# A change to a kernel

A Trainium2 kernel in Tile for eight cores. Each change is traced through the code before it is run; then its result is given, and at the end why.

## The reference

~~~python
import jax, jax.numpy as jnp
from jax import lax
import numpy as np
D_MODEL = 1024
BATCH = 1
SEQ = 512
DEPTH = 1
CHUNK = 64
Q_BLOCK = 128
GLA_HEADS = 4
GLA_DK = 64
GLA_DV = 128
GLA_LOWRANK = 16
GLA_TAU = 16.0
FOX_HEADS = 8
FOX_HD = 64
D_FF = 2816
CONV_W = 3
EPS = 1e-6
GLA_WIDTH = GLA_HEADS * GLA_DV
FOX_WIDTH = FOX_HEADS * FOX_HD
IN_SPLITS = (GLA_HEADS * GLA_DK, GLA_HEADS * GLA_DK, GLA_WIDTH, GLA_WIDTH, GLA_LOWRANK,
             FOX_WIDTH, FOX_WIDTH, FOX_WIDTH, FOX_HEADS, D_MODEL, D_MODEL)
IN_COLS = sum(IN_SPLITS)
IN_OFFSETS = tuple(int(v) for v in np.cumsum(IN_SPLITS)[:-1])
kernel_name = 'hybrid_gla_fox_convffn_block'
def rmsnorm(x, g):
    xf = x.astype(jnp.float32)
    y = xf * lax.rsqrt(jnp.mean(xf * xf, axis=-1, keepdims=True) + EPS)
    return (y * g.astype(jnp.float32)).astype(x.dtype)
def gla_chunked(q, k, v, log_a):
    B, S, H, dk = q.shape
    dv = v.shape[-1]
    n = S // CHUNK
    def blocks(t):
        return t.astype(jnp.float32).reshape(B, n, CHUNK, H, t.shape[-1]).transpose(0, 3, 1, 2, 4)
    qc, kc, vc, la = blocks(q), blocks(k), blocks(v), blocks(log_a)
    b = jnp.cumsum(la, axis=3)
    q_e = qc * jnp.exp(b)
    k_e = kc * jnp.exp(-b)
    causal = jnp.tril(jnp.ones((CHUNK, CHUNK), dtype=bool))
    scores = jnp.where(causal, jnp.einsum('bhnld,bhnmd->bhnlm', q_e, k_e), 0.0)
    o_intra = jnp.einsum('bhnlm,bhnmv->bhnlv', scores, vc)
    b_last = b[:, :, :, -1:, :]
    chunk_kv = jnp.einsum('bhnld,bhnlv->bhndv', kc * jnp.exp(b_last - b), vc)
    decay = jnp.exp(b_last[:, :, :, 0, :])
    def step(state, inp):
        dec, kv = inp
        return dec[..., None] * state + kv, state
    _, prev = lax.scan(step, jnp.zeros((B, H, dk, dv), jnp.float32),
                       (jnp.moveaxis(decay, 2, 0), jnp.moveaxis(chunk_kv, 2, 0)))
    prev = jnp.moveaxis(prev, 0, 2)
    o = o_intra + jnp.einsum('bhnld,bhndv->bhnlv', q_e, prev)
    return o.transpose(0, 2, 3, 1, 4).reshape(B, S, H, dv).astype(v.dtype)
def fox_attention(q, k, v, log_f):
    B, S, H, d = q.shape
    scale = d ** -0.5
    qh, kh, vh = (t.transpose(0, 2, 1, 3) for t in (q, k, v))
    c = jnp.cumsum(log_f.astype(jnp.float32), axis=1).transpose(0, 2, 1)
    outs = []
    for i in range(S // Q_BLOCK):
        lo, hi = i * Q_BLOCK, (i + 1) * Q_BLOCK
        logits = jnp.einsum('bhqd,bhkd->bhqk', qh[:, :, lo:hi], kh[:, :, :hi]).astype(jnp.float32) * scale
        logits = logits + c[:, :, lo:hi, None] - c[:, :, None, :hi]
        mask = jnp.arange(hi)[None, :] <= jnp.arange(lo, hi)[:, None]
        p = jax.nn.softmax(jnp.where(mask, logits, -jnp.inf), axis=-1)
        outs.append(jnp.einsum('bhqk,bhkd->bhqd', p.astype(v.dtype), vh[:, :, :hi]))
    return jnp.concatenate(outs, axis=2).transpose(0, 2, 1, 3)
def causal_dwconv(u, w, bias):
    S = u.shape[1]
    up = jnp.pad(u, ((0, 0), (CONV_W - 1, 0), (0, 0)))
    out = bias
    for j in range(CONV_W):
        out = out + w[j] * up[:, j:j + S]
    return out
def hybrid_layer(x, norm_mix_g, w_in, gla_alpha_w2, gla_alpha_b, gla_out_norm_g,
                 fox_forget_b, fox_q_norm_g, fox_k_norm_g, gate_b, w_gla_branch,
                 w_fox_branch, w_out, norm_ffn_g, w_up, conv_w, conv_b, w_down):
    B, S, _ = x.shape
    h = rmsnorm(x, norm_mix_g)
    gq, gk, gv, gr, glr, fq, fk, fv, ff, g_gla, g_fox = jnp.split(h @ w_in, IN_OFFSETS, axis=-1)
    log_a = jax.nn.log_sigmoid(glr @ gla_alpha_w2 + gla_alpha_b) / GLA_TAU
    o_gla = gla_chunked(gq.reshape(B, S, GLA_HEADS, GLA_DK) * (GLA_DK ** -0.5),
                        gk.reshape(B, S, GLA_HEADS, GLA_DK),
                        gv.reshape(B, S, GLA_HEADS, GLA_DV),
                        log_a.reshape(B, S, GLA_HEADS, GLA_DK))
    o_gla = rmsnorm(o_gla, gla_out_norm_g.reshape(GLA_HEADS, GLA_DV)).reshape(B, S, GLA_WIDTH) * jax.nn.silu(gr)
    fqh = rmsnorm(fq.reshape(B, S, FOX_HEADS, FOX_HD), fox_q_norm_g)
    fkh = rmsnorm(fk.reshape(B, S, FOX_HEADS, FOX_HD), fox_k_norm_g)
    log_f = jax.nn.log_sigmoid(ff + fox_forget_b)
    o_fox = fox_attention(fqh, fkh, fv.reshape(B, S, FOX_HEADS, FOX_HD), log_f).reshape(B, S, FOX_WIDTH)
    y = jax.nn.sigmoid(g_gla + gate_b[0]) * (o_gla @ w_gla_branch) \
        + jax.nn.sigmoid(g_fox + gate_b[1]) * (o_fox @ w_fox_branch)
    x = x + y @ w_out
    a, val = jnp.split(rmsnorm(x, norm_ffn_g) @ w_up, 2, axis=-1)
    a = causal_dwconv(a, conv_w, conv_b)
    return x + (jax.nn.gelu(a) * val) @ w_down
def setup_float32(seed: int = 0) -> dict:
    key = jax.random.key(0)
    ks = jax.random.split(key, 20)
    L = DEPTH
    nrm = jax.random.normal
    return {
        'x': nrm(ks[0], (BATCH, SEQ, D_MODEL), jnp.float32),
        'norm_mix_g': 1.0 + 0.02 * nrm(ks[1], (L, D_MODEL), jnp.float32),
        'w_in': nrm(ks[2], (L, D_MODEL, IN_COLS), jnp.float32) * D_MODEL ** -0.5,
        'gla_alpha_w2': nrm(ks[3], (L, GLA_LOWRANK, GLA_HEADS * GLA_DK), jnp.float32) * GLA_LOWRANK ** -0.5,
        'gla_alpha_b': 0.1 * nrm(ks[4], (L, GLA_HEADS * GLA_DK), jnp.float32),
        'gla_out_norm_g': 1.0 + 0.02 * nrm(ks[5], (L, GLA_WIDTH), jnp.float32),
        'fox_forget_b': 3.0 + nrm(ks[6], (L, FOX_HEADS), jnp.float32),
        'fox_q_norm_g': 1.0 + 0.02 * nrm(ks[7], (L, FOX_HD), jnp.float32),
        'fox_k_norm_g': 1.0 + 0.02 * nrm(ks[8], (L, FOX_HD), jnp.float32),
        'gate_b': 0.1 * nrm(ks[9], (L, 2, D_MODEL), jnp.float32),
        'w_gla_branch': nrm(ks[10], (L, GLA_WIDTH, D_MODEL), jnp.float32) * GLA_WIDTH ** -0.5,
        'w_fox_branch': nrm(ks[11], (L, FOX_WIDTH, D_MODEL), jnp.float32) * FOX_WIDTH ** -0.5,
        'w_out': nrm(ks[12], (L, D_MODEL, D_MODEL), jnp.float32) * D_MODEL ** -0.5,
        'norm_ffn_g': 1.0 + 0.02 * nrm(ks[13], (L, D_MODEL), jnp.float32),
        'w_up': nrm(ks[14], (L, D_MODEL, 2 * D_FF), jnp.float32) * D_MODEL ** -0.5,
        'conv_w': nrm(ks[15], (L, CONV_W, D_FF), jnp.float32) * CONV_W ** -0.5,
        'conv_b': 0.02 * nrm(ks[16], (L, D_FF), jnp.float32),
        'w_down': nrm(ks[17], (L, D_FF, D_MODEL), jnp.float32) * D_FF ** -0.5,
        'norm_final_g': 1.0 + 0.02 * nrm(ks[18], (D_MODEL,), jnp.float32),
    }
def reference_float32(x, norm_mix_g, w_in, gla_alpha_w2, gla_alpha_b, gla_out_norm_g,
              fox_forget_b, fox_q_norm_g, fox_k_norm_g, gate_b, w_gla_branch,
              w_fox_branch, w_out, norm_ffn_g, w_up, conv_w, conv_b, w_down, norm_final_g):
    for l in range(DEPTH):
        x = hybrid_layer(x, norm_mix_g[l], w_in[l], gla_alpha_w2[l], gla_alpha_b[l], gla_out_norm_g[l],
                         fox_forget_b[l], fox_q_norm_g[l], fox_k_norm_g[l], gate_b[l], w_gla_branch[l],
                         w_fox_branch[l], w_out[l], norm_ffn_g[l], w_up[l], conv_w[l], conv_b[l], w_down[l])
    return rmsnorm(x, norm_final_g)
_drawn_inputs = setup_float32
def setup_float32(seed=0):
    import zlib
    import numpy as np
    out = dict(_drawn_inputs(seed))
    spreads = {}
    factors = {'norm_mix_g': 3.38,
     'gla_alpha_b': 3.805,
     'gla_out_norm_g': 8.0,
     'fox_q_norm_g': 8.0,
     'fox_k_norm_g': 8.0,
     'gate_b': 3.737,
     'norm_ffn_g': 11.284,
     'conv_b': 16.702,
     'norm_final_g': 8.444}
    for name, (base, spread) in spreads.items():
        noise = np.random.default_rng([zlib.crc32(name.encode()), seed]).standard_normal(out[name].shape)
        drawn = base * np.exp(spread * noise) if base else spread * noise
        out[name] = __import__('jax').numpy.asarray(drawn.astype(out[name].dtype))
    for name, factor in factors.items():
        out[name] = (out[name] * factor).astype(out[name].dtype)
    return out
def setup_inputs():
    return {k: jnp.asarray(v).astype(jnp.bfloat16) for k, v in setup_float32(0).items()}
def reference(**inputs):
    out = reference_float32(**{k: v.astype(jnp.float32) for k, v in inputs.items()})
    return jax.tree.map(lambda v: v.astype(jnp.bfloat16), out)
~~~

## The kernel

This version passes the check below.

~~~python
import numpy as np
from concourse import bass, mybir
from concourse.libnrt import CoreAddress, get_dma_mask_from_physical, logical_to_physical_core_id
from concourse.masks import make_identity
FP = mybir.dt.float32
BF = mybir.dt.bfloat16
U8 = mybir.dt.uint8
AF = mybir.ActivationFunctionType
ALU = mybir.AluOpType
ENG = mybir.EngineType
GROUPS = [list(range(8))]
ALL8 = ("core_a", "core_b", "hbm")
PAIRS = ("core_a", "core_b")
EPS = 1e-6
FT = (128, 128, 96)
def input_shard_spec():
    return {
        "x": (None, ALL8, None),
        "gla_alpha_w2": (None, None, PAIRS),
        "gla_alpha_b": (None, PAIRS),
        "gla_out_norm_g": (None, PAIRS),
        "fox_forget_b": (None, ALL8),
        "conv_w": (None, None, ALL8),
        "conv_b": (None, ALL8),
    }
def kernel(tc, ins, outs):
    nc = tc.nc
    out = outs[0]
    act = nc.scalar.activation
    vec = nc.vector
    pool = nc.gpsimd
    mm = nc.tensor.matmul
    ld = nc.sync.dma_start
    la = nc.scalar.dma_start
    with (
        tc.sbuf_pool(name="sb", bufs=1) as sb,
        tc.psum_pool(name="ps", bufs=8) as pp,
        tc.manual_schedule(engines={ENG.PE, ENG.SP, ENG.Pool, ENG.DVE, ENG.Activation}),
    ):
        def T(name, shape, dt=BF):
            return sb.tile(shape, dt, name=name)
        def F32(cols=512, parts=128):
            t = sb.tile([128, 512], FP, name="f32", tag="f32", bufs=11)
            return t[:parts, 0:cols]
        def PS(shape=(128, 512), dt=FP):
            return pp.tile(list(shape), dt, name="bank", tag="bank")
        evx = T("evx", [128, 2, 4, 8, 64])
        evgate = [T(f"evgate{i}", [128, 8, 64]) for i in range(2)]
        evg = T("evg", [128, 8, 64])
        evs = T("evs", [64, 8, 128])
        evf = T("evf", [128, 8, 64])
        evh = T("evh", [128, 4, 8, 2, 64])
        evhg = T("evhg", [128, 8, 512])
        evr = T("evr", [128, 8, 64], FP)
        evu = [T(f"evu{i}", [128, 8, 128]) for i in range(3)]
        fin = T("fin", [128, 8, 518], mybir.dt.uint16)
        outst = T("outst", [128, 4, 2, 512])
        wrm = T("wrm", [128, 512])
        vec.memset(wrm[:], 1.0)
        xsl = T("xsl", [64, 1024])
        ld(out=xsl[:], in_=ins["x"][0])
        nc.scalar.preload_act_table_set("abs_reciprocal_sqrt_and_small")
        cg = T("cg", [8, 128])
        la(out=cg[:], in_=ins["norm_mix_g"].rearrange("o (k p) -> (o k) p", p=128))
        wi = ins["w_in"][0].rearrange("(k p) c -> p k c", p=128)
        wff = T("wff", [128, 8, 81])
        la(out=wff[:, :, 65:81], in_=wi[:, :, 1536:1552])
        ident = T("ident", [128, 128])
        make_identity(nc, ident[:])
        w2d = T("w2d", [17, 64])
        pid = nc.sync.partition_id()
        hp = pid // 2
        def wload(dst, off, n):
            return ld(out=dst, in_=wi[:, :, bass.ds(off, n)])
        col = lambda a: a.rearrange("o p -> p o")
        wgv = T("wgv", [128, 8, 128])
        wgqk = T("wgqk", [128, 8, 128])
        wfqk = T("wfqk", [128, 8, 128])
        wgr = T("wgr", [128, 8, 128])
        wgt = T("wgt", [128, 8, 256])
        c1 = T("c1", [128, 3])
        cgate = T("cgate", [128, 2])
        c2 = T("c2", [12, 128])
        c2a = T("c2a", [8, 128])
        pmask = T("pmask", [128, 3], FP)
        par = np.zeros((2, 128, 3), np.float32)
        par[0, 0:64, 0] = 1.0
        par[1, 64:128, 0] = 1.0
        par[0, :, 1] = 1.0
        par[1, :, 2] = 1.0
        ptab = nc.inline_tensor(par, name="parity")
        wload(wfqk[:, :, 0:64], pid * 64 + 1552, 64)
        wload(wfqk[:, :, 64:128], pid * 64 + 2064, 64)
        wload(wff[:, :, 1:65], pid * 64 + 2576, 64)
        wload(wff[:, :, 0:1], pid + 3088, 1)
        wfb = T("wfb", [128, 4, 1024])
        wgb = T("wgb", [128, 4, 1024])
        wo = T("wo", [128, 8, 1024])
        vec.memset(c2[:], 0.0)
        wu = T("wu", [128, 8, 2, 352])
        def load_rest(first):
            gated(wload(wgqk[:, :, 0:64], hp * 64, 64), first)
            wload(wgqk[:, :, 64:128], hp * 64 + 256, 64)
            wload(wgv[:], hp * 128 + 512, 128)
            ld(out=pmask[:], in_=ptab[bass.ds(pid % 2, 1), :, :].rearrange("o p f -> (o p) f"))
            wload(wgr[:], hp * 128 + 1024, 128)
            ld(out=cgate[:], in_=ins["gate_b"][0].rearrange("g c -> (g c)")[bass.ds(pid * 256, 256)].rearrange("(i p) -> p i", p=128))
            wload(wgt[:], pid * 256 + 3096, 256)
            ld(out=c2a[:], in_=ins["norm_ffn_g"].rearrange("o (k p) -> (o k) p", p=128))
            ld(out=wfb[:], in_=ins["w_fox_branch"][0].rearrange("(k p) c -> p k c", p=128))
            load_wgb(0)
            load_wgb(1)
            load_wo(0, 1)
        def load_wgb(h):
            return ld(out=wgb[:, 2 * h:2 * h + 2], in_=ins["w_gla_branch"][0].rearrange("(k p) c -> p k c", p=128)[:, 2 * h:2 * h + 2])
        def load_c2():
            for i in range(3):
                ld(out=c2[3 * i:3 + 3 * i, :FT[i]], in_=ins["conv_w"][0, :, i * 128:i * 128 + FT[i]])
                ld(out=c2[9 + i:10 + i, :FT[i]], in_=ins["conv_b"][:, i * 128:i * 128 + FT[i]])
        def load_wo(a, n):
            v = slice(a, a + 2 * n - 1, 2)
            return ld(out=wo[:, v], in_=ins["w_out"][0].rearrange("(k p) c -> p k c", p=128)[:, v])
        def load_wu(j, lo=0, hi=352):
            wuv = ins["w_up"][0].rearrange("(k p) c -> p k c", p=128)
            return ld(out=wu[:, :, j, lo:hi], in_=wuv[:, :, bass.ds(pid * 352 + j * 2816 + lo, hi - lo)])
        wd = T("wd", [128, 3, 8, 512])
        wdv = ins["w_down"][0].rearrange("(r f) c -> f r c", r=8)
        gz = T("gz", [128, 512])
        def load_gz():
            ld(out=gz[:], in_=ins["norm_final_g"].rearrange("(o c) -> o c", o=1)[:, bass.ds((pid % 2) * 512, 512)].to_broadcast([128, 512]))
        def gated(i, first):
            tc.add_manual_dep(i.ins, first.ins.name, mybir.DependencyInfo(mybir.DependencyClass.Sync, mybir.DependencyReason.DATA), reason="dma turn")
        def load_wd(i, first=None, rs=slice(0, 8), lo=0, hi=512):
            op = ld(out=wd[:FT[i], i, rs, lo:hi], in_=wdv[i * 128:i * 128 + FT[i], rs, bass.ds((pid % 2) * 512 + lo, hi - lo)])
            if first is not None:
                gated(op, first)
        pc = T("pc", [128, 4], FP)
        vec.memset(pc[:, 0:1], EPS)
        vec.memset(pc[0:64, 1:2], 1.0)
        vec.memset(pc[64:128, 1:2], -1.0)
        vec.memset(pc[0:64, 2:3], float(np.log(0.125)))
        vec.memset(pc[64:128, 2:3], 0.0)
        epsc = pc[:, 0:1]
        ones = T("ones", [128, 128])
        vec.memset(ones[:], 1.0)
        blk2 = T("blk2", [128, 128])
        vec.memset(blk2[:], 0.0)
        vec.memset(blk2[0:64, 0:64], 1.0)
        vec.memset(blk2[64:128, 64:128], 1.0)
        zer = T("zer", [128, 128])
        vec.memset(zer[:], 0.0)
        scb = T("scb", [128, 2, 128])
        vec.memset(scb[:], 0.0)
        glrT = T("glrT", [17, 256])
        vec.memset(glrT[:], 1.0)
        gmf = T("gmf", [128, 128])
        pool.affine_select(gmf[:], blk2[:], [[1, 128]], ALU.is_ge, 0.0, base=0, channel_multiplier=-1)
        um = T("um", [128, 128])
        pool.affine_select(um[:], ones[:], [[1, 128]], ALU.is_ge, 0.0, base=0, channel_multiplier=-1)
        tri = T("tri", [128, 128])
        pool.affine_select(tri[:], zer[:], [[-1, 128]], ALU.is_ge, 1e30, base=0, channel_multiplier=1)
        ublk = T("ublk", [128, 128], FP)
        vec.tensor_scalar(ublk[:], gmf[:], -1.0 / 16, None, op0=ALU.mult)
        gm = T("gm", [128, 2, 128], U8)
        vec.tensor_copy(gm[:], gmf[:].unsqueeze(1).to_broadcast([128, 2, 128]))
        sendg = T("sendg", [128, 2, 256])
        pool.memset(sendg[:], 0.0)
        cgf = T("cgf", [128, 8], FP)
        c2f = T("c2f", [128, 12], FP)
        g2f = T("g2f", [128, 8], FP)
        s3 = lambda a: a.rearrange("p (s t) -> p s t", t=64)
        kb = lambda c: c.unsqueeze(2).to_broadcast([128, c.shape[1], 64])
        shared = [evx[:], evgate[0][:], evgate[1][:], evg[:], evs[:], evf[:], evh[:], evr[:], fin[:]] + [e[:] for e in evu]
        with (
            tc.collective(replica_groups=GROUPS, shared_outs=shared, sems=23) as cc,
        ):
            def bcast(i, dst, src, **kw):
                inc = cc.remote_dma_broadcast_einops(dst, src, remote_sem=cc.sems[i], **kw)
                cc.wait_inc(cc.sems[i], inc, acquire=[dst])
            def a2a(i, dst, src):
                bcast(i, dst, src, rearrange="R p S f -> S p R f")
            def ag(i, dst, src):
                bcast(i, dst, src, repeat="R p f -> S p R f")
            wbank = PS()
            def warm(n, cols=512, p=None):
                p = PS() if p is None else p
                for _ in range(n):
                    mm(p[:, 0:cols], lhsT=wrm[:, 0:128], rhs=wrm[:, 0:cols], start=True, stop=True)
            warm(4, p=wbank)
            warm(1, 256, p=wbank)
            pcg = PS([128, 8], BF)
            nc.tensor.transpose(pcg[:], cg[:], ident[0:8, 0:8])
            pxs = [PS([128, 4, 64], BF), PS([128, 4, 64], BF)]
            for k in range(8):
                nc.tensor.transpose(pxs[k // 4][:, k % 4, :], xsl[:, k * 128:(k + 1) * 128], ident[0:64, 0:64])
            warm(1, p=wbank)
            st = T("st", [64, 4], FP)
            junk = T("junk", [64, 2, 512])
            act(junk[:, 0], xsl[:, 0:512], AF.Square, accum_out=st[:, 0:1])
            vec.tensor_tensor_reduce(junk[:, 1], xsl[:, 512:1024], xsl[:, 512:1024], 1.0 / 1024, EPS, ALU.mult, ALU.add, accum_out=st[:, 1:2])
            vec.tensor_copy(cgf[:], pcg[:])
            act(st[:, 3:4], st[:, 0:1], AF.Abs_reciprocal_sqrt, bias=st[:, 1:2], scale=1.0 / 1024)
            nc.scalar.preload_act_table_set("natural_log_exp_and_others")
            la(out=w2d[0:16, :], in_=ins["gla_alpha_w2"][0])
            la(out=w2d[16:17, :], in_=ins["gla_alpha_b"][0:1, :])
            la(out=c1[:, 0:1], in_=ins["fox_forget_b"][0:1, :].to_broadcast([128, 1]))
            la(out=c1[0:64, 1:2], in_=col(ins["fox_q_norm_g"]))
            la(out=c1[64:128, 1:2], in_=col(ins["fox_k_norm_g"]))
            la(out=c1[:, 2:3], in_=col(ins["gla_out_norm_g"]))
            xg = T("xg", [128, 8, 64], FP)
            vec.tensor_tensor(xg[:, 0:4], pxs[0][:], kb(cgf[:, 0:4]), op=ALU.mult)
            dgx = T("dgx", [64, 64])
            vec.tensor_scalar(dgx[:], ident[0:64, 0:64], st[:, 3:4], None, op0=ALU.mult)
            vec.tensor_tensor(xg[:, 4:8], pxs[1][:], kb(cgf[:, 4:8]), op=ALU.mult)
            prs = PS([128, 64])
            mm(prs[:], lhsT=ones[0:64], rhs=dgx[:], start=True, stop=True)
            hs = T("hs", [128, 2, 4, 64])
            for q in range(4):
                h, a = q // 2, 2 * (q % 2)
                hs_op = vec.tensor_tensor(hs[:, h, a:a + 2], xg[:, 2 * q:2 * q + 2], prs[:].unsqueeze(1).to_broadcast([128, 2, 64]), op=ALU.mult)
                bcast((0, 1, 18, 15)[q], evx[:, h, a:a + 2], hs[:, h, a:a + 2], repeat="R p k t -> S p k R t")
            load_rest(hs_op)
            pdv = nc.vector.partition_id()
            half_dve = (pdv % 2) * 256
            res_dve = (pdv % 2) * 2048 + (pdv // 2) * 256
            xs = T("xs", [128, 8, 64])
            for h in range(2):
                vec.tensor_copy(xs[:, 4 * h:4 * h + 4], pxs[h][:])
            hk = lambda k: evx[:, k // 4, k % 4].rearrange("p r t -> p (r t)")
            hkt = lambda k, t: hk(k)[:, t * 128:(t + 1) * 128]
            warm(3, p=wbank)
            ppe = nc.tensor.partition_id()
            half_pe = (ppe % 2) * 256
            even_pe = (ppe // 2) * 256
            warm(4, p=wbank)
            hx = lambda k: hk(k)[:, bass.ds(half_pe, 256)]
            hxt = lambda k, t: hk(k)[:, bass.ds(half_pe + t * 128, 128)]
            def part(p, w, c0, ks, half=False, n=128):
                for k in ks:
                    mm(p[:], lhsT=w[:, k, c0:c0 + n], rhs=hx(k) if half else hk(k), start=(k == 0), stop=(k == 7))
            def proj(w, c0=0, half=False):
                p = PS([128, 256 if half else 512])
                part(p, w, c0, range(8), half)
                return p
            c1f = T("c1f", [128, 3], FP)
            vec.tensor_copy(c1f[:], c1[:])
            vec.tensor_scalar(c1f[0:64, 1:2], c1f[0:64, 1:2], -0.125, None, op0=ALU.mult)
            fb, gqk, gout = c1f[:, 0:1], c1f[:, 1:2], c1f[:, 2:3]
            pfqk = PS()
            ptf = PS([128, 4, 81])
            def tmf(ks):
                for k in ks:
                    for t in range(4):
                        mm(ptf[:, t, :], lhsT=hkt(k, t), rhs=wff[:, k, :], start=(k == 0 and t == 0), stop=(k == 7), skip_group_check=True)
            part(pfqk, wfqk, 0, range(0, 2))
            tmf(range(2))
            part(pfqk, wfqk, 0, range(2, 4))
            tmf(range(2, 4))
            part(pfqk, wfqk, 0, range(4, 8))
            fsq = T("fsq", [128, 512])
            act(fsq[:], pfqk[:], AF.Square)
            tmf(range(4, 6))
            pss = PS()
            mm(pss[:], lhsT=blk2[:], rhs=fsq[:], start=True, stop=True)
            tmf(range(6, 8))
            fr = F32()
            act(fr, pss[:], AF.Ln, bias=epsc, scale=1.0 / 64)
            ffc = T("ffc", [128, 4], FP)
            vec.tensor_scalar(ffc[:], ptf[:, :, 0], fb, None, op0=ALU.add)
            glt = T("glt", [128, 4, 16])
            vec.tensor_copy(glt[:], ptf[:, :, 65:81])
            gbf = T("gbf", [128, 2], FP)
            fl = T("fl", [128, 4, 4], FP)
            fh = T("fh", [128, 4])
            flo = T("flo", [128, 4])
            act(fl[:, 0, :], ffc[:], AF.Abs)
            act(fl[:, 1, :], fl[:, 0, :], AF.Exp, scale=-1.0)
            act(fl[:, 2, :], fl[:, 1, :], AF.Ln, bias=1.0)
            act(fr, fr, AF.Exp, scale=-0.5)
            pgqk = PS([128, 256])
            part(pgqk, wgqk, 0, range(2), True)
            pgl = PS([16, 256])
            for t in range(2):
                mm(pgl[:, t * 128:(t + 1) * 128], lhsT=glt[:].rearrange("p t c -> p (t c)")[:, bass.ds((ppe % 2) * 32 + t * 16, 16)], rhs=ident[:], start=True, stop=True)
            vec.tensor_copy(glrT[0:16, :], pgl[:])
            vec.scalar_tensor_tensor(fl[:, 3, :], ffc[:], 0.0, fl[:, 2, :], op0=ALU.min, op1=ALU.subtract)
            vec.tensor_copy(fh[:], fl[:, 3, :])
            vec.tensor_tensor(flo[:], fl[:, 3, :], fh[:], op=ALU.subtract)
            part(pgqk, wgqk, 0, range(2, 6), True)
            pa = PS([128, 128])
            for t in range(2):
                mm(pa[:, t * 64:(t + 1) * 64], lhsT=glrT[:, t * 128:(t + 1) * 128], rhs=w2d[:], start=True, stop=True)
            pcB = PS()
            pof = PS([128, 4])
            hl = (fh, flo)
            for j in range(4):
                for i, f in enumerate(hl):
                    mm(pcB[:, j * 128:(j + 1) * 128], lhsT=f[:, j:j + 1].to_broadcast([128, 128]), rhs=um[:], start=(i == 0), stop=(i == 1))
            n = 0
            for j in range(3):
                for f in hl:
                    mm(pof[:, j + 1:4], lhsT=ones[:], rhs=f[:, j:j + 1].to_broadcast([128, 3 - j]), start=(n == 0), stop=(n == 5), skip_group_check=True)
                    n += 1
            part(pgqk, wgqk, 0, range(6, 8), True)
            qT = T("qT", [64, 512])
            kT = T("kT", [64, 512])
            vec.scalar_tensor_tensor(kT[:], pfqk[64:128, :], gqk[64:128], fr[64:128, :], op0=ALU.mult, op1=ALU.mult)
            ga = F32(128)
            gb = F32(128)
            act(ga, pa[:], AF.Abs)
            vec.tensor_scalar(gb, pa[:], 0.0, None, op0=ALU.min)
            act(ga, ga, AF.Exp, scale=-1.0)
            act(ga, ga, AF.Ln, bias=1.0)
            vec.scalar_tensor_tensor(qT[:], pfqk[0:64, :], gqk[0:64], fr[0:64, :], op0=ALU.mult, op1=ALU.mult)
            nla = T("nla", [128, 2, 2, 64], FP)
            dup = lambda a: a.rearrange("p (t d) -> p t d", d=64).unsqueeze(2).to_broadcast([128, 2, 2, 64])
            pool.tensor_tensor(nla[:], dup(ga), dup(gb), op=ALU.subtract)
            off = T("off", [128, 4], FP)
            act(off[:, 1:4], pof[:, 1:4], AF.Copy)
            cB = F32()
            act(cB[:, 0:128], pcB[:, 0:128], AF.Copy)
            for j in range(1, 4):
                act(cB[:, j * 128:(j + 1) * 128], pcB[:, j * 128:(j + 1) * 128], AF.Identity, bias=off[:, j:j + 1])
            qe = T("qe", [64, 256])
            ke = T("ke", [64, 256])
            gP = T("gP", [64, 4], FP)
            qd = T("qd", [64, 3, 64])
            qP = T("qP", [64, 4, 64])
            q3 = qe[:].rearrange("p (n l) -> p n l", l=64)
            ge = F32(256)
            gd = T("gd", [64, 4], FP)
            ptg = PS([128, 2, 128])
            def gval(ks):
                for k in ks:
                    for t in range(2):
                        mm(ptg[:, t, :], lhsT=hxt(k, t), rhs=wgv[:, k, :], start=(k == 0 and t == 0), stop=(k == 7), skip_group_check=True)
            tmg = T("tmg", [128, 2, 128])
            fv = T("fv", [128, 4, 64])
            vd = T("vd", [128, 4, 2, 64])
            sendgt = [T(f"sendgt{i}", [128, 8, 64]) for i in range(2)]
            def sigmoid(i, p, e, c):
                act(e[:, c], p[:], AF.Exp, scale=-1.0, bias=gbf[:, i:i + 1])
                yield
                act(e[:, c], e[:, c], AF.Ln, bias=1.0)
                yield
                yield act(sendgt[i][:].rearrange("p s t -> p (s t)")[:, c], e[:, c], AF.Exp, scale=-1.0)
            lg = [F32((t + 1) * 128) for t in range(4)]
            pm = [T(f"pm{t}", [128, (t + 1) * 128]) for t in range(4)]
            pT = [T(f"pT{t}", [128, t + 1, 128]) for t in range(4)]
            dg = [T(f"dg{t}", [128, 128]) for t in range(4)]
            fs = [T(f"fs{t}", [128, 4], FP) for t in range(4)]
            sp = [None] * 4
            def qk(t):
                w = (t + 1) * 128
                sp[t] = PS([128, w])
                mm(sp[t][:], lhsT=qT[:, t * 128:w], rhs=kT[:, 0:w], start=True, stop=False, skip_group_check=True)
                mm(sp[t][:, t * 128:w], lhsT=ident[:], rhs=tri[:], start=False, stop=True, skip_group_check=True)
            def logit(t):
                w = (t + 1) * 128
                vec.tensor_tensor_reduce(lg[t], sp[t][:], cB[:, 0:w], 1.0, 3e38, ALU.add, ALU.min, accum_out=fs[t][:, 0:1])
            def expo(t):
                act(pm[t][:], lg[t], AF.Exp, scale=-1.0, bias=fs[t][:, 0:1], accum_out=fs[t][:, 2:3])
            def diag(t, e=vec):
                vec.reciprocal(fs[t][:, 3:4], fs[t][:, 2:3])
                e.tensor_scalar(dg[t][:], ident[:], fs[t][:, 3:4], None, op0=ALU.mult)
            def ptrans(t, cp=None):
                q = PS([128, t + 1, 128])
                for j in range(t + 1):
                    mm(q[:, j, :], lhsT=pm[t][:, j * 128:(j + 1) * 128], rhs=dg[t][:], start=True, stop=True)
                if cp is None:
                    act(pT[t][:], q[:], AF.Copy)
                else:
                    vec.tensor_copy(pT[t][:], q[:])
            def pv(t):
                w = (t + 1) * 128
                for j in range(t + 1):
                    mm(poT[:, t * 128:w], lhsT=vd[:, j].rearrange("p a d -> p (a d)"), rhs=pT[t][:, j, :], start=(j == 0), stop=(j == t), skip_group_check=True)
            gv = lambda t, lo=0, hi=128: tmg[lo:hi, t, :]
            act(fv[:], ptf[:, :, 1:65], AF.Copy)
            pool.tensor_copy(vd[:], fv[:].unsqueeze(2).to_broadcast([128, 4, 2, 64]))
            gval(range(4))
            qk(3)
            logit(3)
            pcu = PS([128, 256])
            for t in range(2):
                mm(pcu[:, t * 128:(t + 1) * 128], lhsT=nla[:, t].rearrange("p e d -> p (e d)"), rhs=ublk[:],
                   start=True, stop=True)
            act(ge, pcu[:], AF.Exp, scale=pc[:, 1:2], bias=pc[:, 2:3])
            act(gd[:], pcu[0:64, :].rearrange("p (n l) -> p n l", l=64)[:, :, 63], AF.Exp)
            expo(3)
            qk(2)
            logit(2)
            gval(range(4, 8))
            act(tmg[:], ptg[:], AF.Copy)
            expo(2)
            qk(1)
            vec.tensor_tensor(ke[:], pgqk[64:128, :], ge[64:128, :], op=ALU.mult)
            pgr = PS([128, 256])
            part(pgr, wgr, 0, range(3), True)
            logit(1)
            expo(1)
            diag(3)
            vec.tensor_tensor(qe[:], pgqk[0:64, :], ge[0:64, :], op=ALU.mult)
            pool.tensor_copy(gP[:, 0:1], pmask[0:64, 2:3])
            for n in range(3):
                pool.tensor_tensor(gP[:, n + 1:n + 2], gP[:, n:n + 1], gd[:, n:n + 1], op=ALU.mult)
            pool.tensor_tensor(qP[:], q3, gP[:].unsqueeze(2).to_broadcast([64, 4, 64]), op=ALU.mult)
            pool.tensor_tensor(qd[:], q3[:, 1:4], gd[:, 0:3].unsqueeze(2).to_broadcast([64, 3, 64]), op=ALU.mult)
            pkd = PS([128, 2, 64], BF)
            for t in range(2):
                nc.tensor.transpose(pkd[:, t, :], ke[:, t * 128:(t + 1) * 128], ident[0:64, 0:64])
            qk(0)
            part(pgr, wgr, 0, range(3, 6), True)
            ket = T("ket", [128, 2, 64])
            vec.tensor_copy(ket[:], pkd[:])
            logit(0)
            diag(2)
            diag(1)
            ptrans(3)
            expo(0)
            part(pgr, wgr, 0, range(6, 8), True)
            pkv = [PS([64, 2, 128]), PS([64, 2, 128])]
            for n in range(4):
                b = (n % 2) * 64
                mm(pkv[n % 2][:, n // 2, :], lhsT=ket[b:b + 64, n // 2, :], rhs=gv(n // 2, b, b + 64), start=True, stop=True)
            psc = PS([128, 2, 128])
            for t in range(2):
                mm(psc[:, t, :], lhsT=ke[:, t * 128:(t + 1) * 128], rhs=qe[:, t * 128:(t + 1) * 128], start=True, stop=True)
            R = F32(512, 64).rearrange("p (n d) -> p n d", n=4)
            Rb = T("Rb", [64, 3, 128])
            sfin = T("sfin", [64, 128])
            def rstep(n):
                vec.scalar_tensor_tensor(R[:, n + 1, :], R[:, n, :], gd[:, n:n + 1], pkv[(n + 1) % 2][:, (n + 1) // 2, :], op0=ALU.mult, op1=ALU.add)
            vec.tensor_copy(R[:, 0, :], pkv[0][:, 0, :])
            rstep(0)
            rstep(1)
            ptrans(2)
            pgt0 = PS()
            part(pgt0, wgt, 0, range(2))
            diag(0)
            rstep(2)
            sfin_op = vec.tensor_scalar(sfin[:], R[:, 3, :], gd[:, 3:4], None, op0=ALU.mult)
            ag(10, evs[:], sfin[:])
            gated(load_wo(2, 1), sfin_op)
            load_wo(4, 2)
            load_wo(1, 1)
            pool.tensor_copy(Rb[:], R[:, 0:3, :])
            ptrans(1)
            poT = PS()
            pv(3)
            part(pgt0, wgt, 0, range(2, 3))
            ptrans(0, vec)
            pv(2)
            pv(1)
            vec.copy_predicated(scb[:], gm[:], psc[:])
            part(pgt0, wgt, 0, range(3, 4))
            pv(0)
            sl = F32(256)
            act(sl, pgr[:], AF.Exp, scale=-1.0)
            act(sl, sl, AF.Ln, bias=1.0)
            act(sl, sl, AF.Exp, scale=-1.0)
            sendf = T("sendf", [128, 512])
            sendf_op = vec.tensor_scalar(sendf[:], poT[:], pmask[:, 0:1], None, op0=ALU.mult)
            a2a(2, evf[:], s3(sendf[:]))
            vec.tensor_scalar(gbf[:], cgate[:], -1.0, None, op0=ALU.mult)
            part(pgt0, wgt, 0, range(4, 8))
            g0 = sigmoid(0, pgt0, F32(), slice(0, 512))
            next(g0)
            pog = PS([128, 256])
            for t in range(2):
                mm(pog[:, t * 128:(t + 1) * 128], lhsT=gv(t), rhs=scb[:, t, :], start=(t == 0), stop=False, skip_group_check=True)
            for n in range(1, 4):
                mm(pog[:, n * 64:(n + 1) * 64], lhsT=Rb[:, n - 1, :], rhs=qd[:, n - 1, :], start=False, stop=False, skip_group_check=True)
            vec.scalar_tensor_tensor(sl, pgr[:], gout, sl, op0=ALU.mult, op1=ALU.mult)
            mm(pog[:], lhsT=evs[:].rearrange("p r d -> p (r d)")[:, bass.ds(even_pe, 128)], rhs=qP[:].rearrange("p n l -> p (n l)"),
               start=False, stop=True, skip_group_check=True)
            gsq = T("gsq", [128, 256])
            act(gsq[:], pog[:], AF.Square)
            vec.tensor_tensor(sl, pog[:], sl, op=ALU.mult)
            pgt1 = [PS([128, 256]), PS([128, 256])]
            def pgate(h, ks):
                for k in ks:
                    mm(pgt1[h][:], lhsT=wgt[:, k, 128:256], rhs=hk(k)[:, h * 256:(h + 1) * 256], start=(k == 0), stop=(k == 7))
            pgate(0, range(4))
            pgs = PS([128, 256])
            mm(pgs[:], lhsT=ones[:], rhs=gsq[:], start=True, stop=True)
            pgate(0, range(4, 8))
            pgate(1, range(8))
            next(g0)
            grs = F32(256)
            act(grs, pgs[:], AF.Ln, bias=epsc, scale=1.0 / 128)
            act(grs, grs, AF.Exp, scale=-0.5)
            sendg_op = vec.tensor_tensor(sendg[:].rearrange("p a t -> p (a t)")[:, bass.ds(half_dve, 256)], sl, grs, op=ALU.mult)
            a2a(4, evg[:], sendg[:].rearrange("p a (s t) -> p (a s) t", t=64))
            gated(load_wo(3, 2), sendg_op)
            next(g0)
            a2a(3, evgate[0][:], sendgt[0][:])
            e1 = F32()
            g1 = [sigmoid(1, pgt1[h], e1, slice(h * 256, (h + 1) * 256)) for h in range(2)]
            for _ in range(3):
                for g in g1:
                    gate_op = next(g)
            a2a(19, evgate[1][:], sendgt[1][:])
            gated(load_wo(7, 1), gate_op)
            load_wu(0, 0, 256)
            load_c2()
            of = T("of", [128, 4, 64])
            vec.tensor_tensor(of[:], evf[:, 0::2, :], evf[:, 1::2, :], op=ALU.add)
            og = T("og", [128, 4, 64])
            og_op = vec.tensor_tensor(og[:], evg[:, 0::2, :], evg[:, 1::2, :], op=ALU.add)
            psf = PS([128, 8, 64])
            for m in range(8):
                for j in range(4):
                    mm(psf[:, m, :], lhsT=wfb[:, j, m * 128:(m + 1) * 128], rhs=of[:, j, :], start=(j == 0), stop=(j == 3))
            y = T("y", [128, 2, 4, 64])
            yf = [T(f"yf{h}", [128, 4, 64])[:] for h in range(2)]
            yg = [T(f"yg{h}", [128, 4, 64])[:] for h in range(2)]
            warm(1)
            psg = [PS([128, 4, 64]), PS([128, 4, 64])]
            for h in range(2):
                for m in range(4):
                    for j in range(4):
                        mm(psg[h][:, m, :], lhsT=wgb[:, j, (2 * m + h) * 128:(2 * m + h + 1) * 128], rhs=og[:, j, :], start=(j == 0), stop=(j == 3))
            psc1 = F32(256).rearrange("p (k t) -> p k t", t=64)
            act(psc1, psf[:, 1::2], AF.Copy)
            pool.tensor_tensor(yf[1], psc1, evgate[1][:, 4:8], op=ALU.mult)
            vec.tensor_tensor(yf[0], psf[:, 0::2], evgate[0][:, 4:8], op=ALU.mult)
            for h in range(2):
                vec.tensor_tensor(yg[h], psg[h][:], evgate[h][:, 0:4], op=ALU.mult)
                vec.tensor_tensor(y[:, h], yf[h], yg[h], op=ALU.add)
            warm(1)
            px = [PS([128, 2, 64]) for _ in range(4)]
            order = [(k, m) for k in range(0, 8, 2) for m in range(8)] + [(k, m) for q in range(4) for k in range(1, 8, 2) for m in (2 * q, 2 * q + 1)]
            for k, m in order:
                mm(px[m // 2][:, m % 2, :], lhsT=wo[:, k, m * 128:(m + 1) * 128], rhs=y[:, k % 2, k // 2, :],
                   start=(k == 0 and m % 2 == 0), stop=(k == 7), skip_group_check=True)
            xq = T("xq", [128, 8, 64])
            xb = T("xb", [128, 8, 64])
            for q in range(4):
                qs = slice(2 * q, 2 * q + 2)
                vec.tensor_tensor(xb[:, qs], px[q][:], xs[:, qs], op=ALU.add)
                ag((5, 9, 11, 14)[q], evh[:, q].rearrange("p r k t -> p r (k t)"), xb[:, qs].rearrange("p k t -> p (k t)"))
            pg2 = PS([128, 8], BF)
            nc.tensor.transpose(pg2[:], c2a[:], ident[0:8, 0:8])
            vec.tensor_copy(g2f[:], pg2[:])
            pxq = PS([128, 64])
            for h in range(2):
                act(xq[:, 4 * h:4 * h + 4], xb[:, 4 * h:4 * h + 4], AF.Square)
                for k in range(4 * h, 4 * h + 4):
                    mm(pxq[:], lhsT=ones[:], rhs=xq[:, k, :], start=(k == 0), stop=(k == 7))
            xr = T("xr", [128, 64], FP)
            act(xr[:], pxq[:], AF.Ln, bias=epsc, scale=1.0 / 1024)
            last_exp = act(xr[:], xr[:], AF.Exp, scale=-0.5)
            ag(12, evr[:], xr[:])
            gated(load_wu(0, 256, 352), last_exp)
            load_wu(1)
            load_wd(0)
            load_wd(1, rs=slice(0, 4))
            load_gz()
            rall = evr[:].rearrange("p r t -> p (r t)")
            nc.scalar.preload_act_table_set("gelu_apprx_tanh_and_others")
            pc2 = PS([128, 12], BF)
            nc.tensor.transpose(pc2[:], c2[:], ident[0:12, 0:12])
            vec.tensor_copy(c2f[:], pc2[:])
            warm(2)
            for k in range(8):
                vec.tensor_scalar(evhg[:, k].rearrange("p (r t) -> p r t", t=64), evh[:, k // 2, :, k % 2, :], g2f[:, k:k + 1], None, op0=ALU.mult)
            pu = {}
            def up(i, j, ks=range(8)):
                F = FT[i]
                if ks[0] == 0:
                    pu[i, j] = PS([F, 512])
                p = pu[i, j]
                for k in ks:
                    mm(p[:], lhsT=wu[:, k, j, i * 128:i * 128 + F], rhs=evhg[:, k], start=(k == 0), stop=(k == 7))
                return p[:]
            cs = [F32(512, F) for F in FT]
            ars = [F32(512, F) for F in FT]
            w = lambda i, j: c2f[:FT[i], 3 * i + j:1 + 3 * i + j]
            def scale(i, a):
                F = FT[i]
                vec.tensor_tensor(ars[i], a, rall[:F], op=ALU.mult)
                act(cs[i], ars[i], AF.Identity, scale=w(i, 2), bias=c2f[:F, 9 + i:10 + i])
            def conv(i):
                c, ar = cs[i], ars[i]
                vec.scalar_tensor_tensor(c[:, 1:], ar[:, 0:511], w(i, 1), c[:, 1:], op0=ALU.mult, op1=ALU.add)
                vec.scalar_tensor_tensor(c[:, 2:], ar[:, 0:510], w(i, 0), c[:, 2:], op0=ALU.mult, op1=ALU.add)
                act(c, c, AF.Gelu_apprx_tanh)
                pool.tensor_tensor(c, c, rall[:FT[i]], op=ALU.mult)
            def emit(i, v):
                F = FT[i]
                u = T(f"u{i}", [F, 4, 2, 128])
                q = lambda a: a.rearrange("p (a t) -> p a t", a=4)
                vec.tensor_tensor(u[:, :, 0, :], q(cs[i]), q(v), op=ALU.mult)
                op = vec.tensor_copy(u[:, :, 1, :], u[:, :, 0, :])
                a2a(6 + i, evu[i][:F], u[:].rearrange("p a b t -> p (a b) t"))
                if i == 0:
                    load_wd(1, op, rs=slice(4, 8))
                elif i == 1:
                    load_wd(2, op, hi=256)
                else:
                    load_wd(2, op, lo=256)
            for ks in (range(2), range(2, 4)):
                for i in range(2):
                    up(i, 0, ks)
            a0 = up(0, 0, range(4, 8))
            a1 = up(1, 0, range(4, 8))
            a2 = up(2, 0)
            scale(0, a0)
            scale(1, a1)
            conv(0)
            v0 = up(0, 1)
            v1 = up(1, 1)
            conv(1)
            scale(2, a2)
            resT = T("resT", [128, 4, 2, 64])
            for q in range(2):
                vec.tensor_copy(resT[:, 2 * q:2 * q + 2].rearrange("p k a t -> p a k t"),
                                evh[:].rearrange("p q r k t -> p (q r k t)")[:, bass.ds(res_dve + q * 1024, 256)].rearrange("p (a k t) -> p a k t", a=2, k=2))
            emit(0, v0)
            conv(2)
            emit(1, v1)
            emit(2, up(2, 1))
            nc.scalar.preload_act_table_set("abs_reciprocal_sqrt_and_small")
            SL = (slice(0, 256), slice(256, 384), slice(384, 512))
            pd = [PS([128, 256]), PS([128, 128]), PS([128, 128])]
            def down(i, c):
                F = FT[i]
                for r in range(8):
                    mm(pd[c][:], lhsT=evu[i][:F, r, :], rhs=wd[:F, i, r, SL[c]], start=(i == 0 and r == 0), stop=(i == 2 and r == 7), skip_group_check=True)
            for i, c in ((0, 0), (0, 1), (0, 2), (1, 0), (2, 0), (1, 1), (2, 1), (1, 2), (2, 2)):
                down(i, c)
                if (i, c) == (0, 2):
                    for k in range(4):
                        c = max(0, k - 1)
                        o = (k % 2) * 128 if c == 0 else 0
                        mm(pd[c][:, o:o + 128], lhsT=resT[:, k].rearrange("p a t -> p (a t)"), rhs=ident[:],
                           start=False, stop=False, skip_group_check=True)
            zj = T("zj", [128, 512])
            zr = T("zr", [128, 8], FP)
            fz = lambda r, c: fin[:, r, c].bitcast(BF)
            def zsq(c):
                act(zj[:, SL[c]], pd[c][:], AF.Square, accum_out=fin[:, 0, 512 + 2 * c:514 + 2 * c].bitcast(FP))
            def zout(c):
                vec.tensor_tensor(fz(0, SL[c]), pd[c][:], gz[:, SL[c]], op=ALU.mult)
            zout(0)
            zsq(0)
            zout(1)
            zsq(1)
            zsq(2)
            zout(2)
            view = out[0].rearrange("(g p) f -> g p f", p=128)
            turns = ((1,), (2, 3), (4, 5, 6, 7))
            phys = lambda arm, r: logical_to_physical_core_id(arm.logical - arm.logical % 8 + r, arm.node_id_4)
            for arm in tc.SwitchCoreId([ENG.Pool, ENG.SP, ENG.Activation, ENG.DVE], n=128):
                rank = arm.logical % 8
                if rank:
                    dst = CoreAddress.from_physical(phys(arm, 0))
                    turn = 0 if rank == 1 else 1 + rank // 4
                    for part_ in (slice(0, 256), slice(256, 384), slice(512, 518), slice(384, 512)):
                        sem = (20, 21, 22)[turn] if part_.start == 384 else (13, 16, 17)[turn]
                        cc.remote_dma(fin[:, rank, part_], fin[:, 0, part_], remote_sem=cc.sems[sem], pid=dst.pnc, routing_id=dst.rid,
                                      dma_engine_mask=get_dma_mask_from_physical(arm.pa.phys, phys(arm, 0)))
                else:
                    def inc(b, parts):
                        return sum(parts * 2 * bin(get_dma_mask_from_physical(phys(arm, r), arm.pa.phys)).count("1") // 2 for r in turns[b])
                    def late(b):
                        cc.wait_inc(cc.sems[(20, 21, 22)[b]], inc(b, 1), acquire=[fin[:, r, 384:512] for r in turns[b]])
                    def take(b):
                        cc.wait_inc(cc.sems[(13, 16, 17)[b]], inc(b, 3), acquire=[fin[:, r, a] for r in turns[b] for a in (slice(0, 384), slice(512, 518))])
                        g, n = ((0, 1), (1, 1), (2, 2))[b]
                        bs = slice(g, g + n)
                        vec.tensor_reduce(zr[:, bs], fin[:, 2 * g:2 * g + 2 * n, 512:518].bitcast(FP).rearrange("p (g r) c -> p g r c", g=n), axis=mybir.AxisListType.XY, op=ALU.add)
                        act(zr[:, 4 + g:4 + g + n], zr[:, bs], AF.Abs_reciprocal_sqrt, bias=epsc, scale=1.0 / 1024)
                    def give(g, h=slice(0, 2)):
                        vec.tensor_scalar(outst[:, g, h], fz(slice(2 * g + h.start, 2 * g + h.stop), slice(0, 512)), zr[:, 4 + g:5 + g], None, op0=ALU.mult)
                        ld(out=view[g][:, h.start * 512:h.stop * 512], in_=outst[:, g, h].rearrange("p h f -> p (h f)"))
                    take(0)
                    take(1)
                    give(0, slice(0, 1))
                    late(0)
                    give(0, slice(1, 2))
                    take(2)
                    late(1)
                    give(1)
                    late(2)
                    give(2)
                    give(3)
~~~

## The check

Each version is built for the chip and then run in the instruction-level simulator with its race detector on. The run must end, and the outputs must be finite and agree with the reference within bounds. A version can fail by a data race, a semaphore race, a deadlock, NaN or inf, wrong values, a read of memory that it has not written, or a refusal by the build. The simulator fills memory that was never written with NaN and refuses most reads of bytes that still belong to an earlier tile. Tile gives a tile its slot at its first write; tiles of one tag take their slots in the order in which the code first writes them, while other ready work may be reordered; a deadlock over slots is found when the kernel is built.

## Change 1, to the kernel above

~~~diff
--- before.py
+++ after.py
@@ -188,17 +188,17 @@
                     mm(p[:, 0:cols], lhsT=wrm[:, 0:128], rhs=wrm[:, 0:cols], start=True, stop=True)
             warm(4, p=wbank)
             warm(1, 256, p=wbank)
-            pcg = PS([128, 8], BF)
-            nc.tensor.transpose(pcg[:], cg[:], ident[0:8, 0:8])
+            pcg = wbank[:, 0:4].bitcast(BF)
+            nc.tensor.transpose(pcg, cg[:], ident[0:8, 0:8])
             pxs = [PS([128, 4, 64], BF), PS([128, 4, 64], BF)]
             for k in range(8):
                 nc.tensor.transpose(pxs[k // 4][:, k % 4, :], xsl[:, k * 128:(k + 1) * 128], ident[0:64, 0:64])
-            warm(1, p=wbank)
             st = T("st", [64, 4], FP)
             junk = T("junk", [64, 2, 512])
             act(junk[:, 0], xsl[:, 0:512], AF.Square, accum_out=st[:, 0:1])
             vec.tensor_tensor_reduce(junk[:, 1], xsl[:, 512:1024], xsl[:, 512:1024], 1.0 / 1024, EPS, ALU.mult, ALU.add, accum_out=st[:, 1:2])
-            vec.tensor_copy(cgf[:], pcg[:])
+            vec.tensor_copy(cgf[:], pcg)
+            warm(1, p=wbank)
             act(st[:, 3:4], st[:, 0:1], AF.Abs_reciprocal_sqrt, bias=st[:, 1:2], scale=1.0 / 1024)
             nc.scalar.preload_act_table_set("natural_log_exp_and_others")
             la(out=w2d[0:16, :], in_=ins["gla_alpha_w2"][0])
~~~

### Trace

1. The diff, in order.
   - `pcg = PS([128, 8], BF)` becomes `pcg = wbank[:, 0:4].bitcast(BF)`: a [128, 8] bf16 view of the first 16 bytes per partition of the warm-up bank. One allocation of tag "bank" goes away.
   - The transpose now writes `pcg` directly as an access pattern.
   - `warm(1, p=wbank)` moves from after the `pxs` transposes to after `vec.tensor_copy(cgf[:], pcg)`.
   - The copy reads `pcg` instead of `pcg[:]`.

2. Shapes and types. `wbank` is PS() with shape (128, 512) fp32, so `wbank[:, 0:4]` is 4 fp32 = 16 bytes, which bitcasts to 8 bf16. The transpose of `cg` [8, 128] gives [128, 8]. Output dtype BF equals the input dtype BF. The kernel already bitcasts slices, in `fin[:, r, c].bitcast(BF)` and `fin[:, 0, 512 + 2 * c:514 + 2 * c].bitcast(FP)`, though on SBUF tiles. `wbank[:, 0:4]` is a slice AP of the same kind, with a contiguous last dim whose count doubles from 4 to 8. The shape closes.

3. Transpose pairing. The PSUM page of the Trainium skill says a transpose with 2-byte elements writes pairs as 4-byte words, correct where runs are even and start on a 4-byte boundary. Eight elements starting at offset 0 give four aligned words, so every element lands at its own address.

4. Who writes the bank before the transpose? `warm(4, p=wbank)` and `warm(1, 256, p=wbank)` write columns 0:512 and 0:256 with start=True, stop=True. The transpose then overwrites columns 0:4. These are all on PE, whose matmuls complete in program order and use full 128-row tiles or rows starting at 0. Could the transpose accumulate onto the 128.0 values left by warming? A 1- or 2-byte transpose never accumulates; it overwrites. The copy therefore sees the transposed gains.

5. Can a warm matmul clobber `pcg` before the DVE copy? In the changed order the calls on `wbank` are:
   - warm(4), warm(1, 256), transpose;
   - eight transposes into `pxs`;
   - `vec.tensor_copy(cgf[:], pcg)`;
   - warm(1), then later warm(3) and warm(4).
   
   The moved warm comes after the copy in code, so it is a WAR against the copy: Tile tracks RAW/WAR/WAW from the tile access history and emits the wait. Had the warm stayed in place, it would have overwritten `pcg` with 128.0; the move closes that. Does `manual_schedule` keep the dependency tracking? `prs` and other PSUM banks rely on PE-to-DVE waits with none written in the code, so dependencies are emitted under it. The bitcast view must map to the same tile: it is derived from `wbank[:, 0:4]` and carries its tensor, as the `fin` bitcasts do. Even a tracker working by bank would order the pair. No unordered PE write against the DVE read remains.

6. Does the new PE wait close a cycle? PE at the moved warm waits for the DVE copy. DVE before the copy runs the memsets, `gm`, `ublk` and `tensor_tensor_reduce`, which depend on `xsl`, `blk2` and Pool's `gmf`. The copy itself needs the `cg` transpose, which is earlier on PE. None of these needs a PE instruction after the moved warm. The act `st` needs no PE. PE then goes to `prs`, which needs `dgx`, later on DVE and after the copy. No loop.

7. PSUM slots, bufs=8. Before: wbank 1, pcg 2, pxs 3-4, prs 5, pfqk 6, ptf 7, pss 8, then pgqk waits for a release. After: wbank, pxs ×2, prs, pfqk, ptf, pss, pgqk use 8. `wbank` is last touched by warm(4) after `half_pe`. Every later allocation shifts one slot earlier in the sequence. Could a shift create a deadlock? A rotating allocation could change which earlier tile one waits for; with a free pool it waits only for any release. With strict rotation, tile n waits for tile n-8, and removing tile number 2 affects only pairs straddling it: tiles up to pgl formerly waiting on wbank or pcg. pgqk waited for wbank's slot, pgl for pcg's; now pgl waits for wbank, finished before `tmf` begins on PE. Later pairs n, n-8 both shift and stay as they were. This closes without a deadlock.

8. Collision with other banks: `pxs` are now in other slots; each live tile still has its own bank. DVE copying `pcg` while PE writes `pxs` touches distinct banks. `cgf` is read later by `xg` with the same values. `wbank` is otherwise never read, so its contents do not matter.

9. `has_written`: the transpose clears the bits of the bank; later warms use start=True, and no accumulation group is open in `wbank`. That closes.

10. The remaining doubt is the builder accepting a bf16 bitcast PSUM view for the transpose; aligned, correct dtype, nothing printed forbids it. The riskiest access is the copy reading `wbank` next to warming, closed by the placement of `warm(1, p=wbank)` after `vec.tensor_copy(cgf[:], pcg)`. The forecast is a pass.

Verdict before the run: it passes the check (chance of passing: 89 in 100).

### Result

The version passed the check.

## Why change 1 passed

A near version produced NaN or inf:

~~~text
concourse.bass_interp.WorkerFailure: Worker process crashed during simulation: 1 (exit code 1), 2 (exit code 1), 3 (exit code 1), 4 (exit code 1), 5 (exit code 1), 6 (exit code 1), 7 (exit code 1), 8 (exit code 1)
Worker 1 raised bass_rust.NonfiniteError: dt.float32@bank_433_set:[[256, 128], [1, 256]]_acted has 5715 nonfinite elements, 17.4407958984375%
(The other workers' errors are in this exception's `raised`, and on stderr.)
~~~

From that version to this one:

~~~diff
--- before.py
+++ after.py
@@ -194,5 +194,4 @@
             for k in range(8):
                 nc.tensor.transpose(pxs[k // 4][:, k % 4, :], xsl[:, k * 128:(k + 1) * 128], ident[0:64, 0:64])
-            warm(1, p=wbank)
             st = T("st", [64, 4], FP)
             junk = T("junk", [64, 2, 512])
@@ -200,4 +199,5 @@
             vec.tensor_tensor_reduce(junk[:, 1], xsl[:, 512:1024], xsl[:, 512:1024], 1.0 / 1024, EPS, ALU.mult, ALU.add, accum_out=st[:, 1:2])
             vec.tensor_copy(cgf[:], pcg)
+            warm(1, p=wbank)
             act(st[:, 3:4], st[:, 0:1], AF.Abs_reciprocal_sqrt, bias=st[:, 1:2], scale=1.0 / 1024)
             nc.scalar.preload_act_table_set("natural_log_exp_and_others")
~~~

`pcg` is now the first 16 bytes per partition of `wbank`, which `warm` also writes. The easiest break is a `warm` falling between the `cg` transpose and its copy. Here `warm(1, p=wbank)` stands after `vec.tensor_copy(cgf[:], pcg)`, so the copy reads the gains and the warm-up is only a later write that waits for that read.

The near version has the same view but keeps the warm-up before the copy. Everything there is properly ordered, which is why the message is not a race. Each warm-up sums 128 products of 1.0, so every word holds fp32 128.0, or 0x43000000; read as bf16 that is the pair 0 and 128. `cgf` becomes zeros and 128s where gains near 3.38 belong, and the projections grow until an `Exp` overflows. The message counts 5715 nonfinite of 128 × 256 = 32768, 17.44%. It names no line; likely it is `act(ge, pcu[:], AF.Exp, ...)`, the first activation in code order that fits the shape, though the `Exp` of `pgr` fits too.

The rule comes from the code: order follows program order, so a reused buffer keeps its value only if its reader precedes the next writer. In the kernel before the change `pcg` had a bank of its own.

On a chip. No chip run of this version is shown, and a pass in the simulator leaves that open.

The trace in hindsight. The forecast was right. Step 5 decided it: it lists the calls on `wbank` in order and finds the copy ahead of the next warm-up. It also foresaw the near version: the unmoved warm-up would leave 128.0 words, which as bf16 read 0 and 128. Step 7's recount holds: with `pcg` gone, `pgqk` is the eighth bank and `pgl` the ninth, first to need a freed one; its strict rotation was an assumption, not printed. Step 10's doubt, whether the builder takes a bitcast PSUM view as a transpose output, was a guess on the builder and the pass settles it for this build.

To carry over. When a small PSUM tile is folded into a scratch bank that other instructions keep writing, list every write to that bank and check that the reader stands before the next one in code order; tracked dependencies keep whichever order is written, right or wrong.
